# A change to a kernel

A Trainium2 kernel in raw Bass. Each change is traced through the code before it is run; then its result is given, and at the end why.

## The inputs

From the reference program:

~~~python
D_MODEL = 1024
BATCH = 1
SEQ = 512
DEPTH = 2
CHUNK = 64
N_MIXERS = 4
Q_BLOCK = 128
EPS = 1e-6
SUBLN_EPS = 1e-5
NEG = -1e30
N_BUCKETS = 32
MAX_DISTANCE = 128
N_ATT_HEADS = 8
DA_HEADS = N_ATT_HEADS
DA_DIM = D_MODEL // (2 * DA_HEADS)
DA_VDIM = 2 * DA_DIM
CONV_WIDTH = 31
SA_HEADS = N_ATT_HEADS
SA_DIM = D_MODEL // SA_HEADS
SA_LATENT = 256
IDX_HEADS = 8
IDX_DIM = 64
TOPK_MAX = 256
SA_QBLOCK = 64
SA_IN = D_MODEL + SA_LATENT + IDX_HEADS * IDX_DIM + IDX_DIM + IDX_HEADS
SG_CHUNK = 128
SG_WIDTH = 2 * D_MODEL
SG_GROUPS = 8
FFN_DIM = 2816
FFN_CONV = 3
kernel_name = "hybrid_streaming_interleaved_trunk"
~~~

The reference program's inputs, by name, type and shape:

~~~text
x: float32 [1, 512, 1024]
c: float32 [1, 1024]
rel_table: float32 [32, 8]
ada_w: float32 [2, 1024, 6144]
ada_b: float32 [2, 6144]
norm_g: float32 [2, 2, 1024]
final_g: float32 [1024]
da_w_in: float32 [1, 1024, 3072]
da_lam: float32 [1, 4, 64]
da_subln_g: float32 [1, 128]
da_w_out: float32 [1, 1024, 1024]
cv_w_pw1: float32 [1, 1024, 2048]
cv_b_pw1: float32 [1, 2048]
cv_w_dw: float32 [1, 31, 1024]
cv_b_dw: float32 [1, 1024]
cv_ln_g: float32 [1, 1024]
cv_ln_b: float32 [1, 1024]
cv_w_pw2: float32 [1, 1024, 1024]
cv_b_pw2: float32 [1, 1024]
sa_w_in: float32 [0, 1024, 1864]
sa_kv_g: float32 [0, 256]
sa_w_uk: float32 [0, 256, 8, 128]
sa_w_uv: float32 [0, 256, 8, 128]
sa_w_out: float32 [0, 1024, 1024]
sg_w_in: float32 [0, 1024, 4096]
sg_b_in: float32 [0, 4096]
sg_ln_g: float32 [0, 2048]
sg_ln_b: float32 [0, 2048]
sg_w_s: float32 [0, 8, 128, 128]
sg_b_s: float32 [0, 8, 128]
sg_w_out: float32 [0, 2048, 1024]
sg_b_out: float32 [0, 1024]
ff_w_up: float32 [2, 1024, 5632]
ff_w_dw: float32 [2, 3, 5632]
ff_b_dw: float32 [2, 5632]
ff_w_down: float32 [2, 2816, 1024]
~~~

## The kernel

This version passes the check below. Parts that the changes do not touch are left out, as marked.

~~~python
from contextlib import ExitStack
from math import exp
import numpy as np
import concourse.bass as bass
from concourse import mybir
F32 = mybir.dt.float32
F32R = mybir.dt.float32r
ALU = mybir.AluOpType
ACT = mybir.ActivationFunctionType
P = 128
D = 1024
S = 512
DK = D // P
HEADS = 8
HD = D // (2 * HEADS)
QT = S // P
CHUNK = 64
FF = 2816
FM = FF // P
TAPS = 31
N_BUCKETS = 32
EPS = 1e-6
# ... lines 23 to 33 left out
for _name, _n in (("c", DK), ("ada_b", 96), ("norm_g", 32), ("final_g", DK), ("subln_g", 1),
                  ("b_pw1", 16), ("b_dw", 8), ("ln_g", 8), ("ln_b", 8), ("b_pw2", 8),
                  ("w_dw", 8 * TAPS), ("ff", 2 * FM * 8)):
    PARAMS[_name] = PARAM_COLS
    PARAM_COLS += _n
class Phase:
    def __init__(self, group, tile, per_group, groups):
        self.group, self.tile, self.per_group, self.groups = group, tile, per_group, groups
        self.bodies = groups // 2
# ... lines 43 to 47 left out
OUT = HEAD.after(2, DK // 2)
UP0 = OUT.after(2, FM)
DOWN0 = UP0.after(3, DK)
PW1 = DOWN0.after(2, DK)
PW2 = PW1.after(2, DK // 2)
UP1 = PW2.after(2, FM)
DOWN1 = UP1.after(3, DK)
# ... lines 55 to 67 stand in the diff
    def body(self, i):
        self.i, self.n = i, 0
    def loop(self, step):
        self.start, self.n, self.step = self.start + self.n, 0, step
    def tick(self):
        self.n += 1
        return 1
    def now(self, back=0):
        v = self.start + self.n - back
        return v + self.i * self.step if self.step else v
    def end_loop(self, bodies):
        assert self.n == self.step, (self.n, self.step)
        self.start += bodies * self.step
        self.step, self.i, self.n = 0, 0, 0
def trunk(nc, w_tiles, ada_w, params, x_in, consts, table, lam, scratch, out):
    with ExitStack() as ctx:
# ... lines 84 to 87 left out
        def sb(name, shape, dtype=F32):
            t = at(name, shape, dtype, cursor[0])
            offset_of[name] = cursor[0]
            cursor[0] += (4 * int(np.prod(shape[1:])) + 63) // 64 * 64
            return t
        def sem(name):
            return ctx.enter_context(nc.semaphore(name))
# ... lines 95 to 101 left out
        ident = sb("ident", [P, P])
        ones = sb("ones", [P, P])
# ... lines 104 to 130 left out
        bias = sb("bias", [P, HEADS, S])
# ... lines 132 to 155 left out
        ada_late = at("ada_late", [P, 4, 2, S], F32, h_base)
        acc_late = at("acc_late", [P, S], F32, h_base + 4 * 2 * S * 4)
        cursor[0] = big
        u_pad = sb("u_pad", [P, 2, TAPS - 1 + S])
        y = sb("y", [P, DK, S])
        acc_a = sb("acc_a", [P, S])
        acc_b = sb("acc_b", [P, S])
# ... lines 163 to 169 stand in the diff
        SC, PT, OB = 3, 5, 7
        params_in, consts_in = sem("params_in"), sem("consts_in")
        x_landed = [sem(f"x_landed{n}") for n in range(4)]
        raw_landed = [sem("raw_landed0"), sem("raw_landed1")]
        ada_first_landed = [sem(f"ada_first_landed{n}") for n in range(4)]
        ada_landed = [sem(f"ada_landed{n}") for n in range(2)]
        ada_mid_landed = [sem(f"ada_mid_landed{n}") for n in range(2)]
# ... lines 177 to 185 left out
        sq_ready = sem("sq_ready")
        log_ready = sem("log_ready")
        rms_ready = sem("rms_ready")
        h_hi_ready = sem("h_hi_ready")
        qk_hi, v_copied, v_hi_done = sem("qk_hi"), sem("v_copied"), sem("v_hi_done")
        exps = sem("exps")
        pt_hi_done = sem("pt_hi_done")
# ... lines 193 to 198 stand in the diff
        q_done, k_done, sc_done, pt_done = sem("q_done"), sem("k_done"), sem("sc_done"), sem("pt_done")
        o_done, ms_done, ysum_mm, dsq_mm = sem("o_done"), sem("ms_done"), sem("ysum_mm"), sem("dsq_mm")
        dve_step = sem("dve_step")
        dve_setup = sem("dve_setup")
        ada_used = sem("ada_used")
        sq_added = sem("sq_added")
        t_ready, h_ready = sem("t_ready"), sem("h_ready")
        sc_read = sem("sc_read")
        pt_read = sem("pt_read")
        qk_lo, p_ready, o_normed = sem("qk_lo"), sem("p_ready"), sem("o_normed")
# ... lines 209 to 215 stand in the diff
            return prm[:, bass.ds(n + PARAMS[name], 1)]
        def mcol(n):
            return mod[:, n:n + 1] if isinstance(n, int) else mod[:, bass.ds(n, 1)]
        def tile_of(t, n):
            return t[:, n, :] if isinstance(n, int) else t[:, bass.ds(n, 1), :].rearrange("p o s -> p (o s)")
        def f(t):
            return t.bitcast(F32)
        def lin(i, base, step):
            return base + step * i if isinstance(i, int) else i * step + base
        def piece(t, n):
            return t[n] if isinstance(n, int) else t[bass.ds(n, 1)].rearrange("o p n -> p (o n)")
        EPS5, NEG_LAM, SUB_G, EPS6, LSUM, LEXP = 0, 1, 2, 3, 4, 6
        GATE_COL = 40
        NM, SM, RS = 8, 16, 24
        def sm(n, k=1):
            return small[:, n:n + k]
# ... lines 232 to 239 left out
        def _(sp):
# ... lines 241 to 245 left out
            def load_tile(ph, i, l):
                pg = ph.per_group
                if not (isinstance(i, int) and ph.tile + 2 * pg * i + l < 2):
# ... lines 249 to 262 left out
            def load_ada(it, c, n):
                if not (isinstance(it, int) and it == 0 and c == 0 and n < 2):
# ... lines 265 to 267 left out
            with sp.Fori(0, 3) as it:
# ... lines 269 to 291 left out
            with sp.Fori(1, MID + 1) as i:
# ... lines 293 to 297 left out
            with sp.Fori(MID + 1, UP0.bodies) as i:
# ... lines 299 to 303 left out
            with sp.Fori(1, DOWN0.bodies) as i:
# ... lines 305 to 308 left out
            for l in range(4):
                load_tile(PW1, 0, l)
                load_late(DOWN0.bodies - 1, l)
            with sp.Fori(1, PW1.bodies) as i:
                for l in range(4):
                    load_tile(PW1, i, l)
            for ph in (PW2, UP1, DOWN1):
                with sp.Fori(0, ph.bodies) as i:
# ... lines 317 to 323 left out
        def _(pool):
            nc.gpsimd.memset(ones[:], 1.0).then_inc(ones_ready, 1)
            def lo_tile(ph, i, l):
# ... lines 327 to 329 left out
                nc.gpsimd.tensor_tensor(w_lo[:, slot, 0:k], w_raw[:, (ph.tile + l) % 2, 0:k],
                                        f(w_hi[:, slot, 0:k]), ALU.subtract).then_inc(lo_done, 1)
            def conv_part(i, c):
                pool.wait_ge(prod_ready, lin(i, POOL_TAPS * c + 2, 2 * POOL_TAPS))
                pool.wait_ge(y_ready, lin(i, c + 1, 2))
                b = POOL_TAPS * c
                nc.gpsimd.tensor_tensor(acc_p[:], prod[:, b % 3], prod[:, (b + 1) % 3],
                                        ALU.add).then_inc(pool_conv, 2)
                for n in range(2, POOL_TAPS):
                    pool.wait_ge(prod_ready, lin(i, b + n + 1, 2 * POOL_TAPS))
                    pool.wait_ge(pool_conv, lin(i, b + n, 2 * POOL_TAPS))
                    nc.gpsimd.tensor_tensor(acc_p[:], acc_p[:], prod[:, (b + n) % 3],
                                            ALU.add).then_inc(pool_conv, 1)
            def bias_copy(g, par):
                nc.gpsimd.tensor_copy(tmps[par][:], tile_of(bias, g)).then_inc(bias_ready, 1)
# ... lines 345 to 347 left out
            for h in range(HEADS):
                nc.gpsimd.tensor_tensor(bias[:, h, S - P:S], bias[:, h, S - P:S], mask, ALU.add)\
# ... lines 350 to 354 left out
            with pool.Fori(0, 3) as it:
# ... lines 356 to 360 left out
            for ph in (OUT, UP0, DOWN0):
                with pool.Fori(0, ph.bodies) as i:
                    for l in range(2 * ph.per_group):
                        lo_tile(ph, i, l)
            for l in range(4):
                lo_tile(PW1, 0, l)
            with pool.Fori(0, PW1.bodies - 1) as i:
# ... lines 368 to 371 left out
            for c in range(2):
                for l in (2 * c, 2 * c + 1):
                    lo_tile(PW2, 0, l)
                conv_part(PW1.bodies - 1, c)
            for l in range(4):
                lo_tile(PW2, 1, l)
            for ph in (UP1, DOWN1):
                with pool.Fori(0, ph.bodies) as i:
# ... lines 380 to 382 left out
        def _(act):
            act.dma_start(tab[:], table).then_inc(consts_in, 16)
            act.dma_start(ident[:], consts[:, RELS_PAD + 2 * P:RELS_PAD + 3 * P]).then_inc(consts_in, 16)
# ... lines 386 to 388 left out
            def split_tile(ph, i, l):
# ... lines 390 to 393 left out
                nc.scalar.activation(w_hi[:, slot, 0:k], w_raw[:, t % 2, 0:k], ACT.Copy).then_inc(hi_done, 1)
# ... lines 395 to 401 left out
            nc.scalar.activation(rel_rows[:, 0:S], psum[0:HEADS, PT, :], ACT.Copy).then_inc(pt_read, 1)
            act.wait_ge(pt_done, 2)
            nc.scalar.activation(rel_rows[:, S:RELS_PAD], psum[0:HEADS, PT + 1, 0:RELS_PAD - S], ACT.Copy)\
              .then_inc(pt_read, 1)
            act.wait_ge(pt_read, 2)
            act.dma_start(scratch, rel_rows[:]).then_inc(rel_out, 16)
            def inverse_rms(n):
                if n:
                    act.wait_ge(sum_mm, n)
                else:
# ... lines 412 to 418 stand in the diff
                if m >= 2:
                    act.wait_ge(sq_added, m - 1)
                nc.scalar.activation(tmps[m % 2][:], x[:, m], ACT.Square).then_inc(sq_ready, 1)
            inverse_rms(0)
            def hi_of_h(n, m):
                act.wait_ge(t_ready, 8 * n + m + 1)
                nc.scalar.activation(h_hi[:, m], turns[m % 3], ACT.Identity,
                                     bias=mod[:, SHIFT[n] + m:SHIFT[n] + m + 1]).then_inc(h_hi_ready, 1)
# ... lines 427 to 431 left out
            nc.scalar.activation(sm(LEXP, 2), sm(LSUM, 2), ACT.Exp).then_inc(ms_read, 1)
            act.wait_ge(rel_out, 16)
            act.dma_start(bias[:], bass.AP(scratch.tensor, 0, [[1, P], [RELS_PAD, HEADS], [1, S]])).then_inc(rel_back, 16)
# ... lines 435 to 445 left out
            def qk_hi_of(it, c, par):
                act.wait_ge(q_done, lin(it, c + 1, 2))
                nc.scalar.activation(q_hi[:, par], psum[:, 0], ACT.Copy, scale=HD ** -0.5).then_inc(qk_hi, 1)
                act.wait_ge(k_done, lin(it, c + 1, 2))
                nc.scalar.activation(k_hi[:, par], psum[:, 1], ACT.Copy).then_inc(qk_hi, 1)
            qk_hi_of(0, 0, 0)
            for h in range(HEADS):
                act.wait_ge(pt_done, 3 + h)
                nc.scalar.activation(bias[:, h], psum[:, PT + h % 2], ACT.Copy).then_inc(pt_read, 1)
                if h == 1:
                    split_tile(HEAD, 0, 5)
            def attend_act(it, c, splits, next_qk):
                def exp_of(i, mp):
                    act.wait_ge(sc_read, lin(it, SC0 + 8 * c + 2 * i + mp + 1, 16))
                    nc.scalar.activation(z_of(i, mp), z_of(i, mp), ACT.Exp, bias=sm(NM + 2 * i + mp), scale=-1.0,
                                         accum_out=sm(SM + 2 * i + mp)).then_inc(exps, 1)
                def pt_hi_of(i):
                    act.wait_ge(pt_done, lin(it, PT0 + 5 * c + 2 + i, 10))
                    nc.scalar.activation(pt_hi[:, 0:i + 1, P * i:P * (i + 1)],
                                         psum[:, PT + (i + 1) % 2, 0:P * (i + 1)].rearrange("p (j q) -> p j q", q=P),
                                         ACT.Copy).then_inc(pt_hi_done, 1)
                splits = list(splits)
                act.wait_ge(used, lin(it, c + 1, 2))
                nc.scalar.activation(v_t[:], psum[:, 2], ACT.Copy).then_inc(v_copied, 1)
# ... lines 470 to 472 left out
                nc.scalar.activation(v_hi[:].rearrange("p j d -> p (j d)"), psum[:, PT], ACT.Copy).then_inc(v_hi_done, 1)
# ... lines 474 to 492 left out
                nc.scalar.activation(tile_of(o_t, lin(it, c, 2)), psum[:, OB], ACT.Copy).then_inc(o_copied, 1)
                act.wait_ge(o_normed, lin(it, c + 1, 2))
                nc.scalar.activation(o_sq[:], psum[:, OB], ACT.Square).then_inc(o_squared, 1)
                act.wait_ge(ms_done, lin(it, c + 1, 2))
                nc.scalar.activation(o_sq[:], psum[:, OB], ACT.Ln, bias=sm(EPS5), scale=1.0 / (2 * HD)).then_inc(ms_read, 1)
                act.wait_ge(ms_read, lin(it, c + 2, 2))
                nc.scalar.activation(o_sq[:], o_sq[:], ACT.Exp, scale=-0.5).then_inc(o_inv, 1)
            with act.Fori(0, 3) as it:
# ... lines 501 to 504 left out
            for m in range(DK):
                act.wait_ge(o_normed, m + 2)
                nc.scalar.activation(h_hi[:, m], o_t[:, m], ACT.Copy).then_inc(h_hi_ready, 1)
            def squares(i, c, base, per_group):
                for j in range(per_group):
# ... lines 510 to 512 left out
                    nc.scalar.activation(tmps[n % 2][:], tile_of(x, lin(i, n, 2 * per_group)),
                                         ACT.Square).then_inc(sq_ready, 1)
            def residual_phase(ph, then, base, per_group):
                if ph.bodies > 1:
                    with act.Fori(0, ph.bodies - 1) as i:
# ... lines 518 to 520 left out
                for c in range(2):
                    squares(ph.bodies - 1, c, base, per_group)
                    if then:
                        split_group(then, 0, c)
            def up_phase(ph, then, layer):
                def group(i, c, nxt):
                    act.wait_ge(used, lin(i, ph.group + c + 1, 2))
                    act.wait_ge(taps_done, lin(i, FM * layer + c + 1, 2))
                    nc.scalar.activation(pad_g[:, 2:S + 2], psum[:, 2 * c], ACT.Copy).then_inc(pad_ready, 1)
                    nc.scalar.activation(pad_v[:, 2:S + 2], psum[:, 2 * c + 1], ACT.Copy).then_inc(pad_ready, 1)
# ... lines 531 to 533 left out
                with act.Fori(0, ph.bodies - 1) as i:
                    for c in range(2):
                        group(i, c, (ph, i + 1, c))
                for c in range(2):
                    group(ph.bodies - 1, c, (then, 0, c))
            residual_phase(OUT, UP0, 0, 2)
            norm_act(1)
            up_phase(UP0, DOWN0, 0)
            residual_phase(DOWN0, PW1, DK, 1)
            norm_act(2)
            def conv_group(i, c, nxt):
                act.wait_ge(used, lin(i, PW1.group + c + 1, 2))
                if not (isinstance(i, int) and i == 0 and c == 0):
                    act.wait_ge(u_ready, lin(i, c, 2))
# ... lines 548 to 553 stand in the diff
                    if not (isinstance(i, int) and i == 0 and b < 3):
                        act.wait_ge(pool_conv, lin(i, b - 2, 2 * POOL_TAPS))
                    nc.scalar.activation(prod[:, b % 3], u_pad[:, c, n:n + S], ACT.Copy,
                                         scale=col("w_dw", lin(i, TAPS * c + n, 2 * TAPS))).then_inc(prod_ready, 1)
            for c in range(2):
                conv_group(0, c, (PW1, 1, c))
# ... lines 560 to 574 stand in the diff
                act.wait_ge(ln_silu, m + 1)
                nc.scalar.activation(h_hi[:, m], y[:, m], ACT.Copy).then_inc(h_hi_ready, 1)
            residual_phase(PW2, UP1, 2 * DK, 2)
            norm_act(3)
            up_phase(UP1, DOWN1, 1)
            residual_phase(DOWN1, None, 3 * DK, 1)
            norm_act(4)
        @block.tensor
        def _(pe):
            def mm3(dst, slot, k, rhs_hi, rhs_lo, first, last):
                nc.tensor.matmul(dst, w_hi[:, slot, k], rhs_hi, start=first, stop=False)
                nc.tensor.matmul(dst, w_hi[:, slot, k], rhs_lo, start=False, stop=False)
                return nc.tensor.matmul(dst, w_lo[:, slot, k], rhs_hi, start=False, stop=last)
            def weights_ready(ph, i, c, tiles):
                pe.wait_ge(lo_done, lin(i, ph.tile + ph.per_group * c + tiles, 2 * ph.per_group))
            def ada_product(bank, *totals):
                for j in range(4):
                    for n, total in enumerate(totals):
                        last = nc.tensor.matmul(psum[:, bank, j:j + 1], total[:, P * j:P * (j + 1)], ones[:, 0:1],
                                                start=(n == 0), stop=(n == len(totals) - 1))
                last.then_inc(ada_mm, 1)
# ... lines 596 to 599 left out
            def square_sum(n):
                pe.wait_ge(sq_added, DK * (n + 1))
                nc.tensor.matmul(psum[:, OB], ones[:], rms[:], start=True, stop=True).then_inc(sum_mm, 1)
# ... lines 603 to 607 left out
            def turn_bias(h):
# ... lines 609 to 611 left out
                nc.tensor.matmul(psum[:, PT + h % 2], flip, bias[:, h], start=True, stop=True).then_inc(pt_done, 1)
            pe.wait_ge(ones_ready, 1)
            for m in range(DK):
                pe.wait_ge(sq_ready, m + 1)
                nc.tensor.matmul(psum[:, OB], ones[:], tmps[m % 2][:], start=(m == 0),
# ... lines 617 to 619 left out
            def head_products(it, c, steps, base=0):
# ... lines 621 to 624 left out
                if not (isinstance(it, int) and it == 0 and base + c == 0):
                    pe.wait_ge(qk_lo, lin(it, 2 * (c + base), 4))
                for k in range(DK):
                    if isinstance(it, int) and it == 0 and base + c == 0:
# ... lines 629 to 635 left out
                    for step in steps.get(k, ()):
                        step()
                weights_ready(ph, i2, cc, 3)
                if not (isinstance(it, int) and it == 0 and base + c == 0):
                    pe.wait_ge(v_copied, h)
                for k in range(DK):
# ... lines 642 to 644 left out
                    for step in steps.get(DK + k, ()):
                        step()
            def attention_steps(it, c):
# ... lines 648 to 662 left out
                def turn_v():
                    pe.wait_ge(v_copied, lin(it, c + 1, 2))
                    entry_free(0)
                    for j in range(QT):
                        last = nc.tensor.transpose(psum[:, PT, P * j:P * (j + 1)], v_t[:, P * j:P * (j + 1)], ident[:])
                    last.then_inc(pt_done, 1)
                def turn_p(i):
                    pe.wait_ge(p_ready, lin(it, 4 * c + i + 1, 8))
                    entry_free(1 + i)
                    for j in range(i + 1):
                        last = nc.tensor.transpose(psum[:, PT + (i + 1) % 2, P * j:P * (j + 1)],
                                                   z_of(i, 0)[:, P * j:P * (j + 1)], ident[:])
                    last.then_inc(pt_done, 1)
                def output():
                    pe.wait_ge(pt_read, lin(it, PT0 + 6 * c + 5, 12))
                    pe.wait_ge(ms_read, lin(it, c + 1, 2))
                    for j in range(QT):
# ... lines 680 to 682 left out
                        last = nc.tensor.matmul(dst, v_lo[:, j], pt_hi[:, j, P * j:S], start=False, stop=(j == QT - 1))
                    last.then_inc(o_done, 1)
# ... lines 685 to 688 left out
                def mean_square():
                    pe.wait_ge(o_squared, lin(it, c + 1, 2))
                    nc.tensor.matmul(psum[:, OB], ones[:], o_sq[:], start=True, stop=True).then_inc(ms_done, 1)
                return {0: (turn_v, lambda: scores(0)), 1: (lambda: scores(1),), 2: (lambda: scores(2),),
                        3: (lambda: scores(3), lambda: turn_p(0)), 5: (lambda: turn_p(1),), 7: (lambda: turn_p(2),),
                        9: (lambda: turn_p(3),), 12: (output,), 13: (ada,), 15: (mean_square,)}
            beside = {DK + k: (lambda h=k: turn_bias(h),) for k in range(DK)}
            head_products(0, 0, beside)
            with pe.Fori(0, 3) as it:
                head_products(it, 0, attention_steps(it, 0), base=1)
                head_products(it, 1, attention_steps(it, 1), base=1)
            head_products(3, 0, attention_steps(3, 0), base=1)
# ... lines 701 to 713 stand in the diff
                    pair(ph, 0, c, ready)
                with pe.Fori(1, ph.bodies) as i:
                    for c in range(2):
                        pe.wait_ge(bank_sem, lin(i, bank_at + bank_step * (c - 1), 2 * bank_step))
                        pair(ph, i, c)
            def down(ph, layer):
                def group(i, c):
                    weights_ready(ph, i, c, 3)
                    n = 0
                    for j in range(3):
                        for k in range(DOWN_K[j]):
                            if isinstance(i, int) and i == 0 and c == 0:
                                pe.wait_ge(act_ready, FM * layer + n + 2)
                            last = mm3(psum[:, 2 * c], 3 * c + j, k, a_hi[:, n], a_lo[:, n], n == 0, n == FM - 1)
                            n += 1
                    last.then_inc(used, 1)
# ... lines 730 to 735 left out
            pairs(OUT, DK, x_done, 0, 2)
            square_sum(1)
            def late_ada(total, first, n):
                pe.wait_ge(ada_used, lin(n, 8 * (first + 1), 8))
                pe.wait_ge(sc_read, lin(n, LATE0 + first - MID_CH, 1))
                ada_product(4, total[:])
            def up0_pair(i, c):
                pe.wait_ge(pad_ready, lin(i, 2 * (c - 1), 4))
                pair(UP0, i, c)
            for c in range(2):
                pair(UP0, 0, c, 2 * DK)
            with pe.Fori(1, MID + 1) as i:
# ... lines 748 to 750 left out
            with pe.Fori(MID + 1, UP0.bodies) as i:
                for c in range(2):
                    up0_pair(i, c)
            group = down(DOWN0, 0)
            with pe.Fori(1, DOWN0.bodies) as i:
                for c in range(2):
                    pe.wait_ge(x_done, lin(i, DK + c - 1, 2))
                    group(i, c)
                    if c == 0:
# ... lines 760 to 774 stand in the diff
            group = down(DOWN1, 1)
            with pe.Fori(1, DOWN1.bodies) as i:
                for c in range(2):
                    pe.wait_ge(x_done, lin(i, 3 * DK + c - 1, 2))
                    group(i, c)
            square_sum(4)
        @block.vector
        def _(dve):
            own = Count()
            V = nc.vector
            V.memset(sm(EPS5), SUBLN_EPS).then_inc(dve_step, own.tick())
            V.memset(sm(EPS6), EPS).then_inc(dve_step, own.tick())
            def lambda_sums():
                dve.wait_ge(consts_in, 64)
                dve.wait_ge(params_in, 16)
                V.tensor_tensor(lam_p[:], lam_t[:, 0:4:2], lam_t[:, 1:4:2], ALU.mult).then_inc(dve_step, own.tick())
                dve.wait_ge(dve_step, own.now())
                V.reduce_sum(sm(LSUM, 2), lam_p[:], mybir.AxisListType.X).then_inc(dve_setup, 1)
                V.tensor_scalar(sm(SUB_G), col("subln_g"), 1.0 - LAMBDA_INIT, None, ALU.mult).then_inc(o_normed, 1)
            def add_squares(n, buf):
                dve.wait_ge(sq_ready, n)
                V.tensor_tensor(rms[:], rms[:], tmps[buf][:], ALU.add).then_inc(sq_added, 1)
            dve.wait_ge(dve_step, own.now())
            def ada_part(buf, k, total, first_at):
                scalar = cact[:, k:k + 1]
                if k == 0:
                    V.tensor_scalar(total, buf, scalar, None, ALU.mult).then_inc(ada_used, 1)
                else:
                    dve.wait_ge(ada_used, first_at)
                    V.scalar_tensor_tensor(out=total, in0=buf, scalar=scalar, in1=total,
                                           op0=ALU.mult, op1=ALU.add).then_inc(ada_used, 1)
            def first_chunk(ch):
                for n in range(4):
                    p = 4 * ch + n
                    dve.wait_ge(ada_first_landed[p % 4], 16 * (p // 4 + 1))
                    for kk in range(2):
# ... lines 811 to 813 left out
                        if n == 0:
                            V.tensor_scalar(total, ada_first[:, p % 4, kk], cact[:, k:k + 1], None, ALU.mult)\
                             .then_inc(ada_used, 1)
                        else:
                            dve.wait_ge(ada_used, 2 * p + kk - 1)
                            V.scalar_tensor_tensor(out=total, in0=ada_first[:, p % 4, kk], scalar=cact[:, k:k + 1],
                                                   in1=total, op0=ALU.mult, op1=ALU.add).then_inc(ada_used, 1)
            def first_out(ch):
                to = FIRST_AT[ch]
                dve.wait_ge(ada_mm, ch + 1)
                V.tensor_tensor(mod[:, to:to + 4], psum[:, SC + ch % 2, 0:4],
                                prm[:, PARAMS["ada_b"] + to:PARAMS["ada_b"] + to + 4], ALU.add).then_inc(sc_read, 1)
            def gain_of(n, lo, hi):
                s, g = SHIFT[n] + DK, PARAMS["norm_g"] + DK * n
                V.tensor_scalar(gain[:, n, lo:hi], mod[:, s + lo:s + hi], 1.0, None, ALU.add)\
                 .then_inc(dve_step, own.tick())
                dve.wait_ge(dve_step, own.now())
                V.tensor_tensor(gain[:, n, lo:hi], gain[:, n, lo:hi], prm[:, g + lo:g + hi], ALU.mult)\
                 .then_inc(dve_step, own.tick())
                dve.wait_ge(dve_step, own.now())
            def norm_tiles(n, lo, hi):
                for m in range(lo, hi + 1):
                    if m < hi:
                        if m >= 3:
                            dve.wait_ge(h_ready, HI_AT[n] + m - 2)
                        V.scalar_tensor_tensor(out=turns[m % 3], in0=x[:, m], scalar=gain[:, n, m:m + 1],
                                               in1=rms[:], op0=ALU.mult, op1=ALU.mult).then_inc(t_ready, 1)
                    if m > lo:
                        dve.wait_ge(h_hi_ready, HI_AT[n] + m)
                        V.scalar_tensor_tensor(out=h_lo[:, m - 1], in0=turns[(m - 1) % 3],
                                               scalar=mod[:, SHIFT[n] + m - 1:SHIFT[n] + m],
                                               in1=f(h_hi[:, m - 1]), op0=ALU.add, op1=ALU.subtract)\
# ... lines 846 to 864 left out
            V.tensor_tensor(sm(NEG_LAM), sm(LEXP + 1), sm(LEXP), ALU.subtract).then_inc(dve_step, own.tick())
            dve.wait_ge(dve_step, own.now())
            V.tensor_scalar(sm(NEG_LAM), sm(NEG_LAM), -LAMBDA_INIT, None, ALU.add).then_inc(dve_step, own.tick())
            def norm(n):
# ... lines 869 to 874 left out
                for m in range(DK):
                    V.scalar_tensor_tensor(out=x[:, m], in0=x[:, m], scalar=col("final_g", m),
                                           in1=rms[:], op0=ALU.mult, op1=ALU.mult).then_inc(t_ready, 1)
            def qk_lo_of(it, c, par):
                dve.wait_ge(qk_hi, lin(it, 2 * c + 1, 4))
                V.scalar_tensor_tensor(out=q_lo[:, par], in0=psum[:, 0], scalar=HD ** -0.5, in1=f(q_hi[:, par]),
                                       op0=ALU.mult, op1=ALU.subtract).then_inc(qk_lo, 1)
                dve.wait_ge(qk_hi, lin(it, 2 * c + 2, 4))
                V.tensor_tensor(k_lo[:, par], psum[:, 1], f(k_hi[:, par]), ALU.subtract).then_inc(qk_lo, 1)
            qk_lo_of(0, 0, 0)
            def attend(it, c, next_qk):
                def logits(i):
                    dve.wait_ge(sc_done, lin(it, 8 * c + 2 * i + 2, 16))
                    V.memset(sm(GATE_COL + QT * c + i), 0.0).then_inc(dve_step, own.tick())
                    for mp in range(2):
                        w = P * (i + 1)
                        V.tensor_tensor_reduce(z_of(i, mp), psum[:, SC + mp, 0:w],
                                               tmps[c][:, S - w:S], -1.0, HUGE, ALU.add, ALU.min,
                                               sm(NM + 2 * i + mp)).then_inc(sc_read, 1)
                def mix(i):
                    dve.wait_ge(exps, lin(it, 8 * c + 2 * i + 2, 16))
                    V.reciprocal(sm(RS + 2 * i, 2), sm(SM + 2 * i, 2)).then_inc(dve_step, own.tick())
                    dve.wait_ge(dve_step, own.now())
                    V.tensor_scalar(z_of(i, 1), z_of(i, 1), sm(RS + 2 * i + 1), sm(NEG_LAM), ALU.mult, ALU.mult)\
                     .then_inc(dve_step, own.tick())
                    dve.wait_ge(dve_step, own.now())
                    V.scalar_tensor_tensor(out=z_of(i, 0), in0=z_of(i, 0), scalar=sm(RS + 2 * i), in1=z_of(i, 1),
                                           op0=ALU.mult, op1=ALU.add).then_inc(p_ready, 1)
                def pt_lo_of(i):
                    dve.wait_ge(pt_hi_done, lin(it, 4 * c + i + 1, 8))
                    cols = slice(P * i, P * (i + 1))
                    V.tensor_tensor(pt_lo[:, 0:i + 1, cols],
                                    psum[:, PT + (i + 1) % 2, 0:P * (i + 1)].rearrange("p (j q) -> p j q", q=P),
                                    f(pt_hi[:, 0:i + 1, cols]), ALU.subtract).then_inc(pt_read, 1)
# ... lines 909 to 917 left out
                V.tensor_tensor(v_lo[:].rearrange("p j d -> p (j d)"), psum[:, PT],
                                f(v_hi[:].rearrange("p j d -> p (j d)")), ALU.subtract).then_inc(pt_read, 1)
# ... lines 920 to 939 left out
                ab = prm[:, b4:b4 + 4] if isinstance(it, int) else prm[:, bass.ds(b4, 4)]
                V.tensor_tensor(to, psum[:, PT + 1, 0:4], ab, ALU.add).then_inc(pt_read, 1)
                dve.wait_ge(o_inv, lin(it, c + 1, 2))
                o_g = tile_of(o_t, lin(it, c, 2))
                V.scalar_tensor_tensor(out=o_g, in0=o_g, scalar=sm(SUB_G), in1=o_sq[:],
                                       op0=ALU.mult, op1=ALU.mult).then_inc(o_normed, 1)
            own.loop(24)
            with dve.Fori(0, 3) as it:
                own.body(it)
                attend(it, 0, (it, 1, 1))
                attend(it, 1, (it + 1, 0, 0))
            own.end_loop(3)
# ... lines 952 to 956 left out
            for m in range(DK):
                dve.wait_ge(h_hi_ready, DK + m + 1)
                V.tensor_tensor(h_lo[:, m], o_t[:, m], f(h_hi[:, m]), ALU.subtract).then_inc(h_ready, 1)
            def clear_sum(n):
                dve.wait_ge(t_ready, DK * n)
                V.memset(rms[:], 0.0).then_inc(dve_step, own.tick())
                dve.wait_ge(dve_step, own.now())
# ... lines 964 to 968 left out
            def residual(i, c, ph, base, per_group, gate):
                dve.wait_ge(used, lin(i, ph.group + c + 1, 2))
                for j in range(per_group):
                    n = per_group * c + j
                    xt = tile_of(x, lin(i, n, 2 * per_group))
                    V.scalar_tensor_tensor(out=xt, in0=psum[:, 2 * c + j], scalar=mcol(lin(i, gate + n, 2 * per_group)),
                                           in1=xt, op0=ALU.mult, op1=ALU.add).then_inc(x_done, 1)
# ... lines 976 to 983 left out
            def late_out(first, n):
                dve.wait_ge(ada_mm, lin(n, first + 1, 1))
                c4 = lin(n, 4 * first, 4)
                to = mod[:, c4:c4 + 4] if isinstance(n, int) else mod[:, bass.ds(c4, 4)]
                b4 = lin(n, PARAMS["ada_b"] + 4 * first, 4)
                ab = prm[:, b4:b4 + 4] if isinstance(n, int) else prm[:, bass.ds(b4, 4)]
                V.tensor_tensor(to, psum[:, 4, 0:4], ab, ALU.add).then_inc(sc_read, 1)
            def up(layer):
                def group(i, c):
                    w = [col("ff", lin(i, 8 * (FM * layer + c) + n, 16)) for n in range(8)]
                    dve.wait_ge(pad_ready, lin(i, 2 * (FM * layer + c) + 1, 4))
                    V.tensor_scalar(tmp0[:], pad_g[:, 2:S + 2], w[2], w[3], ALU.mult, ALU.add)\
                     .then_inc(dve_step, own.tick())
                    dve.wait_ge(pad_ready, lin(i, 2 * (FM * layer + c) + 2, 4))
                    dve.wait_ge(act_ready, lin(i, FM * layer + c + 1, 2))
                    V.tensor_scalar(tmp1[:], pad_v[:, 2:S + 2], w[6], w[7], ALU.mult, ALU.add)\
                     .then_inc(dve_step, own.tick())
                    dve.wait_ge(dve_step, own.now(back=1))
                    V.scalar_tensor_tensor(out=tmp0[:], in0=pad_g[:, 1:S + 1], scalar=w[1], in1=tmp0[:],
                                           op0=ALU.mult, op1=ALU.add).then_inc(dve_step, own.tick())
                    dve.wait_ge(dve_step, own.now(back=1))
                    V.scalar_tensor_tensor(out=tmp1[:], in0=pad_v[:, 1:S + 1], scalar=w[5], in1=tmp1[:],
                                           op0=ALU.mult, op1=ALU.add).then_inc(dve_step, own.tick())
                    dve.wait_ge(dve_step, own.now(back=1))
                    V.scalar_tensor_tensor(out=tmp0[:], in0=pad_g[:, 0:S], scalar=w[0], in1=tmp0[:],
                                           op0=ALU.mult, op1=ALU.add).then_inc(conv_g, 1)
                    dve.wait_ge(dve_step, own.now())
                    V.scalar_tensor_tensor(out=tmp1[:], in0=pad_v[:, 0:S], scalar=w[4], in1=tmp1[:],
                                           op0=ALU.mult, op1=ALU.add).then_inc(taps_done, 1)
                    dve.wait_ge(silu_done, lin(i, FM * layer + c + 1, 2))
                    dve.wait_ge(taps_done, lin(i, FM * layer + c + 2, 2))
                    V.tensor_tensor(tmp1[:], tmp0[:], tmp1[:], ALU.mult).then_inc(dve_step, own.tick())
                    dve.wait_ge(dve_step, own.now())
                    m = lin(i, c, 2)
                    V.tensor_copy(tile_of(a_hi, m), tmp1[:]).then_inc(dve_step, own.tick())
                    dve.wait_ge(dve_step, own.now())
                    V.tensor_tensor(tile_of(a_lo, m), tmp1[:], f(tile_of(a_hi, m)), ALU.subtract)\
                     .then_inc(act_ready, 1)
                if layer == 0:
# ... lines 1023 to 1026 left out
                    own.loop(12)
                    with dve.Fori(1, MID) as i:
                        own.body(i - 1)
# ... lines 1030 to 1034 left out
                    own.end_loop(MID - 1)
# ... lines 1036 to 1038 left out
                first = MID + 1 if layer == 0 else 0
                own.loop(12)
                with dve.Fori(first, FM // 2) as i:
                    own.body(i - first)
                    for c in range(2):
                        group(i, c)
                own.end_loop(FM // 2 - first)
            clear_sum(1)
            for i in range(OUT.bodies):
# ... lines 1048 to 1052 left out
            def down0(i, first):
                residual(i, 0, DOWN0, DK, 1, GATE[1])
                if not first:
# ... lines 1056 to 1061 left out
            with dve.Fori(1, DOWN0.bodies) as i:
                down0(i, False)
            late_out(LATE_CH, DOWN0.bodies - 1)
            V.tensor_tensor(gated_bias[:], mod[:, GATE[2]:GATE[2] + DK],
                            prm[:, PARAMS["b_pw2"]:PARAMS["b_pw2"] + DK], ALU.mult).then_inc(dve_step, own.tick())
            norm(2)
            for m in range(DK):
# ... lines 1069 to 1075 stand in the diff
                                       in1=sig[:], op0=ALU.add, op1=ALU.mult).then_inc(u_ready, 1)
# ... lines 1077 to 1113 stand in the diff
                V.tensor_tensor(h_lo[:, m], y[:, m], f(h_hi[:, m]), ALU.subtract).then_inc(h_ready, 1)
            clear_sum(3)
            for i in range(PW2.bodies):
                for c in range(2):
                    residual(i, c, PW2, 2 * DK, 2, GATE[2])
            norm(3)
            up(1)
            clear_sum(4)
            with dve.Fori(0, DOWN1.bodies) as i:
# ... lines 1123 to 1139 left out
def kernel(**inputs):
# ... lines 1141 to 1149 left out
    def down_tiles(w):
        t = np.zeros((DK, 3, P, D), np.float32)
# ... lines 1152 to 1156 left out
        return t.reshape(3 * DK, P, D)
    pairs = lambda n: [m + n * j for m in range(n) for j in range(2)]
    w_tiles = np.concatenate([
        tiles(a["da_w_in"][0], [m + HEADS * j for m in range(HEADS) for j in range(3)]),
        tiles(a["da_w_out"][0], list(range(DK))),
        tiles(a["ff_w_up"][0], pairs(FM)), down_tiles(a["ff_w_down"][0]),
        tiles(a["cv_w_pw1"][0], pairs(DK)), tiles(a["cv_w_pw2"][0], list(range(DK))),
        tiles(a["ff_w_up"][1], pairs(FM)), down_tiles(a["ff_w_down"][1])])
# ... lines 1165 to 1168 left out
    w_dw = a["cv_w_dw"][0].reshape(TAPS, DK, P).transpose(2, 1, 0)
    params = np.concatenate([columns(a[n]) if n != "w_dw" else w_dw.reshape(P, -1) for n in (
        "c", "ada_b", "norm_g", "final_g", "da_subln_g", "cv_b_pw1", "cv_b_dw", "cv_ln_g", "cv_ln_b",
        "cv_b_pw2", "w_dw")] + [ff.reshape(P, -1)], axis=1)
# ... lines 1173 to 1184 left out
    return np.ascontiguousarray(got.transpose(2, 1, 0).reshape(1, S, D))
~~~

## The check

Each version is built for the chip and then run in the instruction-level simulator with its race detector on. The run must end, and the outputs must be finite and agree with the reference within bounds. A version can fail by a data race, a semaphore race, a deadlock, NaN or inf, wrong values, a read of memory that it has not written, or a refusal by the build. The simulator fills memory that was never written with NaN and refuses most reads of bytes that still belong to an earlier tile. The race detector takes semaphore waits and drains, with what follows from them, as order. Queue order serves between TensorE's matmuls and transposes, except in the row-tile case below; on another engine it does not order a compute instruction's write after an earlier compute instruction's read, whatever the distance. It also counts as data races, when nothing orders them, two engines on one PSUM bank and 32-partition quadrant, reads included; two matmuls from different row tiles of one tiling mode into one bank and quadrant; and two Pool instructions in which different Q7 cores both read or both write the same 16 partitions, the cores being counted from each operand's start partition. A wait on an engine's compute instruction covers its earlier compute instructions. Most reads of SBUF or PSUM bytes last written under another tensor's name are refused, padding included.

## Change 1, to the kernel above

~~~diff
--- before.py
+++ after.py
@@ -55,13 +55,16 @@
 HEAD_FROM_2 = Phase(2, 6, 3, HEADS - 2)
 PW1_FROM_2 = Phase(PW1.group + 2, PW1.tile + 4, 2, DK - 2)
 LATE0 = 4 + 8 * HEADS
+SQ_ORDER = (4, 5, 0, 1, 2, 3, 6, 7)
 FIRST_AT = (0, DK, DK // 2, DK + DK // 2)
 MID = 8
 MID_CH, LATE_CH = 12, 12 + MID
 SHIFT = (0, 24, 48, 72)
 GATE = (16, 40, 64, 88)
 HI_AT = (0, 2 * DK, 3 * DK, 5 * DK)
-POOL_TAPS = 9
+POOL_TAPS, PE_TAPS = 9, 4
+DVE_FROM = POOL_TAPS + PE_TAPS
+SHIFT_TILES = 3
 class Count:
     def __init__(self):
         self.start, self.step, self.i, self.n = 0, 0, 0, 0
@@ -163,7 +166,10 @@
         acc_p = sb("acc_p", [P, S])
         prod = sb("prod", [P, 3, S])
         sig = sb("sig", [P, S])
-        mean = sb("mean", [P, S])
+        diag = sb("diag", [P, 2, PE_TAPS, P])
+        shift = sb("shift", [P, S])
+        delta = sb("delta", [P, S])
+        rstd = sb("rstd", [P, S])
         dev_sq = sb("dev_sq", [P, 2, S])
         assert cursor[0] <= end
         psum = ctx.enter_context(nc.psum_tensor("psum", [P, 8, S], F32))
@@ -193,6 +199,7 @@
         o_copied, o_squared, ms_read, o_inv = sem("o_copied"), sem("o_squared"), sem("ms_read"), sem("o_inv")
         pad_ready, silu_done = sem("pad_ready"), sem("silu_done")
         sig_ready, prod_ready = sem("sig_ready"), sem("prod_ready")
+        diag_ready = sem("diag_ready")
         devsq_ready, ln_rstd, ln_silu = sem("devsq_ready"), sem("ln_rstd"), sem("ln_silu")
         used = sem("used")
         sum_mm, ada_mm = sem("sum_mm"), sem("ada_mm")
@@ -209,7 +216,8 @@
         x_done = sem("x_done")
         conv_g, taps_done, act_ready = sem("conv_g"), sem("taps_done"), sem("act_ready")
         u_ready, y_ready = sem("u_ready"), sem("y_ready")
-        dev_ready, ln_inv, ln_t = sem("dev_ready"), sem("ln_inv"), sem("ln_t")
+        taps_mm = sem("taps_mm")
+        shift_ready, dev_ready, var_ready, ln_t = sem("shift_ready"), sem("dev_ready"), sem("var_ready"), sem("ln_t")
         def col(name, n=0):
             if isinstance(n, int):
                 return prm[:, PARAMS[name] + n:PARAMS[name] + n + 1]
@@ -412,7 +420,7 @@
                     act.wait_ge(sq_added, DK)
                     act.wait_ge(dve_step, 2)
                 nc.scalar.activation(rms[:], psum[:, OB], ACT.Ln, bias=sm(EPS6), scale=1.0 / D).then_inc(log_ready, 1)
-                act.wait_ge(log_ready, n + 1)
+                act.wait_ge(log_ready, n + 1 if n < 3 else n + 2)
                 nc.scalar.activation(rms[:], rms[:], ACT.Exp, scale=-0.5).then_inc(rms_ready, 1)
             for m in range(DK):
                 act.wait_ge(x_landed[m // 2], 16)
@@ -548,6 +556,12 @@
                 nc.scalar.activation(sig[:], psum[:, 2 * c + 1], ACT.Sigmoid,
                                      bias=col("b_pw1", lin(i, DK + c, 2))).then_inc(sig_ready, 1)
                 split_group(*nxt)
+                if not (isinstance(i, int) and i == 0):
+                    act.wait_ge(taps_mm, lin(i, c - 1, 2))
+                for n in range(PE_TAPS):
+                    nc.scalar.activation(diag[:, c, n], ident[:], ACT.Copy,
+                                         scale=col("w_dw", lin(i, TAPS * c + POOL_TAPS + n, 2 * TAPS)))\
+                      .then_inc(diag_ready, 1)
                 act.wait_ge(u_ready, lin(i, c + 1, 2))
                 for n in range(POOL_TAPS):
                     b = POOL_TAPS * c + n
@@ -560,15 +574,24 @@
             with act.Fori(1, PW1.bodies - 1) as i:
                 for c in range(2):
                     conv_group(i, c, (PW1, i + 1, c))
+            def dev_square(n):
+                m = SQ_ORDER[n]
+                if m >= DK // 2:
+                    act.wait_ge(y_ready, m + 2)
+                else:
+                    act.wait_ge(dev_ready, m + 1)
+                if n >= 2:
+                    act.wait_ge(dsq_mm, n - 1)
+                nc.scalar.activation(dev_sq[:, n % 2], y[:, m], ACT.Square).then_inc(devsq_ready, 1)
             for c in range(2):
                 conv_group(PW1.bodies - 1, c, (PW2, 0, c))
-            for m in range(DK):
-                act.wait_ge(dev_ready, m + 1)
-                if m >= 2:
-                    act.wait_ge(dsq_mm, m - 1)
-                nc.scalar.activation(dev_sq[:, m % 2], y[:, m], ACT.Square).then_inc(devsq_ready, 1)
-            act.wait_ge(ln_inv, 1)
-            nc.scalar.activation(mean[:], mean[:], ACT.Sqrt).then_inc(ln_rstd, 1)
+                dev_square(c)
+            for n in range(2, DK):
+                dev_square(n)
+            act.wait_ge(var_ready, 1)
+            nc.scalar.activation(rstd[:], rstd[:], ACT.Ln, bias=sm(EPS6)).then_inc(log_ready, 1)
+            act.wait_ge(log_ready, 4)
+            nc.scalar.activation(rstd[:], rstd[:], ACT.Exp, scale=-0.5).then_inc(ln_rstd, 1)
             for m in range(DK):
                 act.wait_ge(ln_t, m + 1)
                 nc.scalar.activation(y[:, m], y[:, m], ACT.Silu, bias=col("ln_b", m)).then_inc(ln_silu, 1)
@@ -701,13 +724,16 @@
             for _, steps in sorted(attention_steps(3, 1).items()):
                 for step in steps:
                     step()
-            def pair(ph, i, c, ready=None):
+            def pair(ph, i, c, ready=None, beside=()):
                 weights_ready(ph, i, c, 2)
                 for k in range(DK):
                     if ready is not None:
                         pe.wait_ge(h_ready, ready + k + 1)
                     for j in range(2):
                         last = mm3(psum[:, 2 * c + j], 3 * c + j, k, h_hi[:, k], h_lo[:, k], k == 0, k == DK - 1)
+                    if k == DK // 2 - 1:
+                        for step in beside:
+                            step()
                 last.then_inc(used, 1)
             def pairs(ph, ready, bank_sem, bank_at, bank_step):
                 for c in range(2):
@@ -760,15 +786,46 @@
                         late_ada(acc_late, LATE_CH, i - 1)
             late_ada(acc_late, LATE_CH, DOWN0.bodies - 1)
             square_sum(2)
-            pairs(PW1, 3 * DK, u_ready, 0, 1)
-            for m in range(DK):
+            def pe_taps(t):
+                pe.wait_ge(diag_ready, PE_TAPS * (t + 1))
+                pe.wait_ge(u_ready, t + 1)
+                if t >= 2:
+                    pe.wait_ge(y_ready, t)
+                for n in range(PE_TAPS):
+                    tap = POOL_TAPS + n
+                    last = nc.tensor.matmul(psum[:, 6 + t % 2], diag[:, t % 2, n], u_pad[:, t % 2, tap:tap + S],
+                                            start=(n == 0), stop=(n == PE_TAPS - 1))
+                last.then_inc(taps_mm, 1)
+            def shift_sum(m):
                 pe.wait_ge(y_ready, m + 2)
-                last = nc.tensor.matmul(psum[:, 4], ones[:], y[:, m], start=(m == 0), stop=(m == DK - 1))
-            last.then_inc(ysum_mm, 1)
-            for m in range(DK):
-                pe.wait_ge(devsq_ready, m + 1)
-                nc.tensor.matmul(psum[:, 5], ones[:], dev_sq[:, m % 2], start=(m == 0),
-                                 stop=(m == DK - 1)).then_inc(dsq_mm, 1)
+                last = nc.tensor.matmul(psum[:, 4], ones[:], y[:, m], start=(m == 0), stop=(m == SHIFT_TILES - 1))
+                if m == SHIFT_TILES - 1:
+                    last.then_inc(ysum_mm, 1)
+            def dev_sums(n):
+                m = SQ_ORDER[n]
+                if m >= DK // 2:
+                    pe.wait_ge(y_ready, m + 2)
+                else:
+                    pe.wait_ge(dev_ready, m + 1)
+                last = nc.tensor.matmul(psum[:, 5], ones[:], y[:, m], start=(n == 0), stop=(n == DK - 1))
+                if n == DK - 1:
+                    last.then_inc(ysum_mm, 1)
+                pe.wait_ge(devsq_ready, n + 1)
+                pe.wait_ge(shift_ready, 1)
+                nc.tensor.matmul(psum[:, 4], ones[:], dev_sq[:, n % 2], start=(n == 0),
+                                 stop=(n == DK - 1)).then_inc(dsq_mm, 1)
+            for t in range(DK):
+                beside = [lambda t=t: pe_taps(t - 1)] if t else []
+                if 2 <= t < 2 + SHIFT_TILES:
+                    beside.append(lambda t=t: shift_sum(t - 2))
+                if t >= DK - 2:
+                    beside.append(lambda t=t: dev_sums(t - (DK - 2)))
+                if t >= 2:
+                    pe.wait_ge(u_ready, t - 1)
+                pair(PW1, t // 2, t % 2, 3 * DK if t < 2 else None, beside)
+            pe_taps(DK - 1)
+            for n in range(2, DK):
+                dev_sums(n)
             pairs(PW2, 4 * DK, x_done, 2 * DK, 2)
             square_sum(3)
             pairs(UP1, 5 * DK, pad_ready, 2 * FM, 2)
@@ -1069,7 +1126,7 @@
                 V.tensor_scalar(x[:, m], x[:, m], gated_bias[:, m:m + 1], None, ALU.add).then_inc(dve_step, own.tick())
             V.memset(u_pad[:, :, 0:TAPS - 1], 0.0).then_inc(y_ready, 1)
             dve.wait_ge(y_ready, 1)
-            def conv(i, c):
+            def conv(i, c, shifted):
                 w = [col("w_dw", lin(i, TAPS * c + n, 2 * TAPS)) for n in range(TAPS)]
                 dve.wait_ge(sig_ready, lin(i, c + 1, 2))
                 V.scalar_tensor_tensor(out=u_pad[:, c, TAPS - 1:], in0=psum[:, 2 * c], scalar=col("b_pw1", lin(i, c, 2)),
@@ -1077,37 +1134,53 @@
                 dve.wait_ge(u_ready, lin(i, c + 1, 2))
                 V.tensor_scalar(acc_a[:], u_pad[:, c, TAPS - 1:TAPS - 1 + S], w[TAPS - 1], col("b_dw", lin(i, c, 2)),
                                 ALU.mult, ALU.add).then_inc(dve_step, own.tick())
-                V.tensor_scalar(acc_b[:], u_pad[:, c, TAPS - 2:TAPS - 2 + S], w[TAPS - 2], None, ALU.mult)\
-                 .then_inc(dve_step, own.tick())
-                for n in range(TAPS - 3, POOL_TAPS - 1, -1):
+                if shifted:
+                    V.scalar_tensor_tensor(out=acc_b[:], in0=u_pad[:, c, TAPS - 2:TAPS - 2 + S], scalar=w[TAPS - 2],
+                                           in1=shift[:], op0=ALU.mult, op1=ALU.subtract).then_inc(dve_step, own.tick())
+                    m = lin(i, c - DK // 2, 2)
+                    V.tensor_tensor(tile_of(y, m), tile_of(y, m), shift[:], ALU.subtract).then_inc(dev_ready, 1)
+                else:
+                    V.tensor_scalar(acc_b[:], u_pad[:, c, TAPS - 2:TAPS - 2 + S], w[TAPS - 2], None, ALU.mult)\
+                     .then_inc(dve_step, own.tick())
+                for n in range(TAPS - 3, DVE_FROM - 1, -1):
                     total = acc_a if n % 2 == 0 else acc_b
                     dve.wait_ge(dve_step, own.now(back=1))
                     V.scalar_tensor_tensor(out=total[:], in0=u_pad[:, c, n:n + S], scalar=w[n], in1=total[:],
                                            op0=ALU.mult, op1=ALU.add).then_inc(dve_step, own.tick())
+                dve.wait_ge(taps_mm, lin(i, c + 1, 2))
+                dve.wait_ge(dve_step, own.now(back=1))
+                V.tensor_tensor(acc_a[:], acc_a[:], psum[:, 6 + c], ALU.add).then_inc(dve_step, own.tick())
                 dve.wait_ge(dve_step, own.now())
                 V.tensor_tensor(acc_a[:], acc_a[:], acc_b[:], ALU.add).then_inc(dve_step, own.tick())
                 dve.wait_ge(pool_conv, lin(i, POOL_TAPS * (c + 1), 2 * POOL_TAPS))
                 dve.wait_ge(dve_step, own.now())
                 V.tensor_tensor(tile_of(y, lin(i, c, 2)), acc_a[:], acc_p[:], ALU.add).then_inc(y_ready, 1)
-            own.loop(2 * (TAPS - POOL_TAPS + 1))
-            with dve.Fori(0, PW1.bodies) as i:
-                own.body(i)
-                for c in range(2):
-                    conv(i, c)
-            own.end_loop(PW1.bodies)
-            dve.wait_ge(ysum_mm, 1)
-            V.tensor_scalar(mean[:], psum[:, 4], 1.0 / D, None, ALU.mult).then_inc(dve_step, own.tick())
+            for first, shifted in ((0, False), (PW1.bodies // 2, True)):
+                own.loop(2 * (TAPS - DVE_FROM + 2))
+                with dve.Fori(first, first + PW1.bodies // 2) as i:
+                    own.body(i - first)
+                    for c in range(2):
+                        conv(i, c, shifted)
+                own.end_loop(PW1.bodies // 2)
+                if not shifted:
+                    dve.wait_ge(ysum_mm, 1)
+                    V.tensor_scalar(shift[:], psum[:, 4], 1.0 / (P * SHIFT_TILES), None, ALU.mult)\
+                     .then_inc(shift_ready, 1)
+                    dve.wait_ge(shift_ready, 1)
+            dve.wait_ge(ysum_mm, 2)
+            V.tensor_scalar(delta[:], psum[:, 5], 1.0 / D, None, ALU.mult).then_inc(dve_step, own.tick())
+            dve.wait_ge(dve_step, own.now())
+            V.tensor_tensor(rstd[:], delta[:], delta[:], ALU.mult).then_inc(dve_step, own.tick())
+            dve.wait_ge(dsq_mm, DK)
+            dve.wait_ge(dve_step, own.now())
+            V.scalar_tensor_tensor(out=rstd[:], in0=psum[:, 4], scalar=1.0 / D, in1=rstd[:],
+                                   op0=ALU.mult, op1=ALU.subtract).then_inc(var_ready, 1)
+            for m in range(DK):
+                V.tensor_tensor(y[:, m], y[:, m], delta[:], ALU.subtract).then_inc(dve_step, own.tick())
+            dve.wait_ge(ln_rstd, 1)
             dve.wait_ge(dve_step, own.now())
             for m in range(DK):
-                V.tensor_tensor(y[:, m], y[:, m], mean[:], ALU.subtract).then_inc(dev_ready, 1)
-            dve.wait_ge(dsq_mm, DK)
-            dve.wait_ge(dev_ready, DK)
-            V.tensor_scalar(mean[:], psum[:, 5], 1.0 / D, EPS, ALU.mult, ALU.add).then_inc(dve_step, own.tick())
-            dve.wait_ge(dve_step, own.now())
-            V.reciprocal(mean[:], mean[:]).then_inc(ln_inv, 1)
-            dve.wait_ge(ln_rstd, 1)
-            for m in range(DK):
-                V.scalar_tensor_tensor(out=y[:, m], in0=y[:, m], scalar=col("ln_g", m), in1=mean[:],
+                V.scalar_tensor_tensor(out=y[:, m], in0=y[:, m], scalar=col("ln_g", m), in1=rstd[:],
                                        op0=ALU.mult, op1=ALU.mult).then_inc(ln_t, 1)
             for m in range(DK):
                 dve.wait_ge(h_hi_ready, 4 * DK + m + 1)
~~~

### Trace

1. The hunks in order.
   - Constants: `SQ_ORDER`, `PE_TAPS = 4`, `DVE_FROM = 13`, `SHIFT_TILES = 3`.
   - SBUF: `mean` is removed; `diag` [P,2,4,P], `shift`, `delta` and `rstd` are added.
   - Semaphores: `diag_ready`, `taps_mm`, `shift_ready` and `var_ready` are added; `ln_inv` is removed.
   - `inverse_rms`: the `log_ready` threshold changes for n = 3 and n = 4.
   - ACT `conv_group`: it builds four diagonal tiles per channel tile.
   - ACT tail: `dev_square(n)` goes in SQ_ORDER, two of its calls interleaved with the last two `conv_group` calls; Ln/Exp replaces Sqrt.
   - PE `pair`: a `beside` list runs after k = 3.
   - PE PW1 section: `pe_taps` (banks 6, 7), `shift_sum` (bank 4), `dev_sums` (banks 5 and 4) and an unrolled t loop.
   - DVE `conv`: 16 middle taps, an add from bank 6 + c, and a shifted variant. The LayerNorm tail is rewritten around `delta` and `rstd`.

2. Space. `diag` takes 2·4·128·4 = 4096 bytes, the three new tiles 6144, and `mean` gives back 2048, so growth is 8192 bytes per partition. The start of the region and `end` are in left-out lines, so the total cannot be formed. `assert cursor[0] <= end` guards it.

3. The `log_ready` counts. Norms 0, 1 and 2 give 3. The LayerNorm Ln raises it to 4, and `act.wait_ge(log_ready, 4)` matches. Norm 3 raises it to 5 and waits n + 2 = 5. Norm 4 raises it to 6 and waits 6. The counts agree.

4. DVE tick count per `conv`: acc_a 1, acc_b 1, n = 28 down to 13 gives 16, the bank add 1, the acc_b add 1: 20. Two per body is 40, and `own.loop(2 * (31 - 13 + 2))` is 40. The shifted acc_b form ticks once too, while the y subtraction uses `dev_ready`. Before the bank add, `own.now(back=1)` leaves out only the n = 13 update of acc_b, so acc_a's n = 14 update is covered.

5. `diag` reuse. Does ACT overwrite `diag[:, c]` while PE reads it? At t = 2 (i = 1, c = 0) `act.wait_ge(taps_mm, lin(i, c - 1, 2))` waits 1, the end of `pe_taps(0)`. At t = 7 it waits 6, the end of `pe_taps(5)`, which read slot 1. The slots are safe. `pe_taps(t)` waits `diag_ready` 4(t+1), which ACT issues in `conv_group` t after `split_group`.

6. Banks 6 and 7. `pe_taps(2)` writes bank 6 after `y_ready` 2, which is y[0] finished, so DVE has read bank 6 by then. `pe_taps(3)` waits 3, which covers bank 7. The earlier ACT read of bank OB = 7 in norm 2 precedes `u_ready` through rms, h, used and sig. No conflict appears.

7. Overwrite of `u_pad[:, c]` by DVE at t + 2: DVE already waited `taps_mm` t + 1 in conv t, so PE has finished with that half.

8. Bank 4. `shift_sum(0..2)` runs in pairs 2, 3 and 4 and needs `y_ready` 2, 3 and 4. `shift_sum(0)` in pair 2 follows `pe_taps(1)`, and y[0] needs `taps_mm` 1, already issued. DVE then reads bank 4 into `shift`. The second use of bank 4 in `dev_sums` comes after `pe.wait_ge(shift_ready, 1)`. That order is sound.

9. Does the interleaving of `dev_sums` with the pairs make progress? PW1 has DK = 8 groups, so `PW1.bodies` = 4. The t loop runs 0 to 7, and `if t >= DK - 2` adds `dev_sums(0)` to t = 6 and `dev_sums(1)` to t = 7. In `pair` these steps run at `if k == DK // 2 - 1`, k = 3, while `last.then_inc(used, 1)` stands after k = 7.
   For t = 0 the list is empty. For t = 3 it is `pe_taps(2)` and `shift_sum(1)`, whose inputs hang on pairs 0 to 2 only. For t = 6 it is `pe_taps(5)` and then `dev_sums(0)`.

10. `dev_sums(0)` has m = SQ_ORDER[0] = 4. It first waits `y_ready` 6. y[4] is finished by DVE at conv (2, 0), which needs `taps_mm` 5 from `pe_taps(4)`, run in pair 5; that wait can be met. Next is `pe.wait_ge(devsq_ready, n + 1)`, value 1. The old code waited m + 1 from m = 0 on this semaphore, so it counts from zero here. The only printed increment is in `dev_square`.

11. Who runs `dev_square(0)`, and when? On ACT the tail is `conv_group(PW1.bodies - 1, c, (PW2, 0, c))` followed by `dev_square(c)`. For c = 0 that is `conv_group(3, 0)` and then `dev_square(0)`. `conv_group` begins with `act.wait_ge(used, lin(i, PW1.group + c + 1, 2))`: i = 3, c = 0 gives G + 7, with G = `PW1.group`. After pair 0 `used` is G + 1, after pair 5 it is G + 6, after pair 6 it is G + 7. So ACT reaches `dev_square(0)` only after pair 6 completes.

12. Can that be an off-by-one? For t = 0 ACT waits G + 1, which is pair 0, and it needs that pair's bank 1 for the sigmoid. The mapping of conv group t to pair t is therefore exact. No other `dev_square` call is printed before it; the loop `act.Fori(1, PW1.bodies - 1)` holds `conv_group` for i = 1, 2 only. Both queues take their instructions in program order, since the Trainium skill describes ACT as strict FIFO and lets PE pull only weight loads ahead, not matmuls. PE's k = 4..7 products of pair 6 cannot pass the wait.

13. State at the stop: PE sits in pair 6 after k = 3 with `devsq_ready` = 0 and wants 1. ACT sits at `conv_group(3, 0)` with `used` = G + 6 and wants G + 7. DVE in conv (3, 0) waits for `sig_ready` 7, which ACT has not produced. Each side needs the other, whatever the timing.

14. Remaining places, briefly. DVE's y − `delta` waits `dsq_mm` 8, which follows all squares and column sums. The y − `shift` update for m = 0..3 comes after `ysum_mm` 1, and y[3] is not read by `shift_sum`. The variance is the mean square in bank 4 minus `delta` squared; the algebra holds because `shift` is subtracted from every tile, through acc_b for tiles 4 to 7. Each `tensor_tensor` there has at most one PSUM input.

15. Weighing. The race and count checks before pair 6 close with the quoted waits. The cycle between `pe.wait_ge(devsq_ready, 1)` inside pair 6 and `act.wait_ge(used, G + 7)` ahead of `dev_square(0)` is certain on every schedule. The only open matter is the unseen space total. The forecast is a deadlock in the PW1 section.

Verdict before the run: it deadlocks (chance of passing: 3 in 100).

### Result

The version deadlocked.

~~~text
DeadlockException: Deadlock detected!
simulate(): machine quiescent with 7 timeline(s) still parked — deadlock:
  Core 0: ACT waits for PE, PE waits for ACT.
  The program has branches, so an instruction said to be still to come may never run.
  Core 0: ACT is stuck at I-2222 (EventSemaphore, just before kernel.py:556): used (Sem151) is 48 and must be >= 49. PE I-4721 (Matmult, kernel.py:610) would add 1, but comes 25 instructions after I-4696, where PE is stuck; 13 more instructions would add to it.
  Core 0: PE is stuck at I-4696 (EventSemaphore, just before kernel.py:815): devsq_ready (Sem148) is 0 and must be >= 1. ACT I-2254 (Activation, kernel.py:585) would add 1, but comes 19 instructions after I-2222, where ACT is stuck; 7 more instructions would add to it.
  Core 0: PL is stuck at I-1105 (TensorTensor, kernel.py:338): hi_done (Sem128) is 116 and must be >= 117. ACT I-2226 (Activation, kernel.py:402) would add 1, but comes 3 instructions after I-2222, where ACT is stuck; 27 more instructions would add to it.
  Core 0: SP is stuck at I-8435 (FusedRegOps, just before kernel.py:260): lo_done (Sem125) is 116 and must be >= 117. PL I-1105 (TensorTensor, kernel.py:338) would add 1, but PL is stuck at it; 17 more instructions would add to it.
  Core 0: DVE is stuck at I-8631 (FusedRegOps, just before kernel.py:1132): sig_ready (Sem145) is 6 and must be >= 7. ACT I-2223 (Activation, kernel.py:556) would add 1, but comes 1 instruction after I-2222, where ACT is stuck; 1 more instruction would add to it.
~~~

## Trying a fix

Steps 11 and 13 found it: `used` 48 of 49 is G + 6 against G + 7, `devsq_ready` 0 of 1. `dev_square(n)` follows pair 6 + n, so `dev_sums(n)` must come later: `dev_sums(0)` in pair 7, and `dev_sums(1)`, the same slip, after pair 7.

~~~diff
--- before.py
+++ after.py
@@ -819,11 +819,11 @@
                 if 2 <= t < 2 + SHIFT_TILES:
                     beside.append(lambda t=t: shift_sum(t - 2))
-                if t >= DK - 2:
-                    beside.append(lambda t=t: dev_sums(t - (DK - 2)))
+                if t == DK - 1:
+                    beside.append(lambda: dev_sums(0))
                 if t >= 2:
                     pe.wait_ge(u_ready, t - 1)
                 pair(PW1, t // 2, t % 2, 3 * DK if t < 2 else None, beside)
             pe_taps(DK - 1)
-            for n in range(2, DK):
+            for n in range(1, DK):
                 dev_sums(n)
             pairs(PW2, 4 * DK, x_done, 2 * DK, 2)
~~~

`dev_square(0)` needs `used` G + 7, and its products need `y_ready` 7 through Pool; pairs 0 to 6 supply both before pair 7 waits. `dev_square(1)` needs G + 8, now given before `dev_sums(1)`. Order, start and stop flags and counts stay, as does the `dsq_mm` chain. The space assertion was already passed by the build. The risk left is a race or wrong values in the tail, which the deadlock hid; the printed waits there close. Chance of passing: 86 in 100.

The patched version passed the check.

The run confirms the new order in the simulator; the patched version was not run on a chip. The patch cures the fault and gives up one overlap: `dev_sums(1)` no longer runs inside pair 7. That half was not tested alone. "`dev_sums(n)` must come later" holds only while ACT's order stays: `dev_square(0)` itself needs only `y_ready` 6, so moving the squares ahead of `conv_group` is another place to mend. That rests on the code.

## Why change 1 failed

The rule comes from the code and the message: an increment behind a wait in the same queue cannot help to meet that wait. Before the change, the column sums and the sums of squares, the latter with the `devsq_ready` waits, stood after `pairs(PW1, 3 * DK, u_ready, 0, 1)`, so PE had issued every PW1 increment of `used` first. The Trainium skill's page on debugging hangs lists an unsatisfiable set of semaphore waits as a cause, so a chip would hang too; not run.

The trace in hindsight. Steps 9 to 13 decided it, and they hold. Step 2 left the space total open because its bounds are in left-out lines; the build reached the simulator, which settles that `assert cursor[0] <= end` held. The failing run did not reach the tail after pair 6 that step 14 checks; the patched version passed with the LayerNorm arithmetic and the order of its sums unchanged.

To carry over. When work that waits on another engine is slipped into the middle of a group before that group's completion increment, find the instruction that meets the wait. Check that neither its own waits nor those earlier in its queue need, directly or through another engine, that group's increment or anything else that stands behind the inserted wait.
